# A change to a kernel

A Trainium2 kernel in raw Bass. Each change is traced through the code before it is run; then its result is given, and at the end why.

## The inputs

From the reference program:

~~~python
D_MODEL = 1024
BATCH = 1
SEQ = 256
DEPTH = 4
DEC_BATCH = 8
DEC_SEQ = 1
PAST_LEN = 256
PAGE_SIZE = 128
N_MIXERS = 3
N_RET_LAYERS = (DEPTH + 2) // 3
N_POOL_LAYERS = (DEPTH + 1) // 3
N_ATT_LAYERS = DEPTH // 3
RET_HEADS = 4
RET_DK = D_MODEL // RET_HEADS
RET_DV = 2 * D_MODEL // RET_HEADS
RET_CHUNK = 128
RET_IN = 2 * RET_HEADS * RET_DK + 2 * RET_HEADS * RET_DV
POOL_WINDOWS = (2, 4, 8, 16)
POOL_GROUPS = len(POOL_WINDOWS)
POOL_GW = D_MODEL // POOL_GROUPS
POOL_PREV = max(POOL_WINDOWS) - 1
ATT_GROUPS = ((128, 1), (512, 4), (2048, 16))
ATT_HEADS = 16
ATT_DH = D_MODEL // ATT_HEADS
ATT_IN = len(ATT_GROUPS) * 3 * ATT_HEADS * ATT_DH
FFN_HIDDEN = ((8 * D_MODEL + 3 * 256 - 1) // (3 * 256)) * 256
NORM_EPS = 1e-6
GN_EPS = 1e-5
NEG_INF = -1e30
kernel_name = 'hybrid_retention_pool_dilated_decoder_step'
_drawn_inputs = setup_inputs
def setup_inputs(seed: int = 0) -> dict:
    key = jax.random.key(seed)
    ks = jax.random.split(key, 16)
    d = D_MODEL
    def nrm(k, shape, scale=1.0):
        return jax.random.normal(k, shape, jnp.float32) * scale
    wb = [min(w, PAST_LEN) for (w, _) in ATT_GROUPS]
    return {
        'x_prompt': nrm(ks[0], (BATCH, SEQ, d)),
        'x_sample': nrm(ks[1], (DEC_BATCH, DEC_SEQ, d)),
        'state_ret': nrm(ks[2], (N_RET_LAYERS, DEC_BATCH, RET_HEADS, RET_DK, RET_DV)),
        'state_pool': nrm(ks[3], (N_POOL_LAYERS, DEC_BATCH, POOL_PREV, d)),
        'cache_kv_g0': nrm(ks[4], (N_ATT_LAYERS, DEC_BATCH, wb[0], 2, ATT_HEADS, ATT_DH)),
        'cache_kv_g1': nrm(ks[5], (N_ATT_LAYERS, DEC_BATCH, wb[1], 2, ATT_HEADS, ATT_DH)),
        'cache_kv_g2': nrm(ks[6], (N_ATT_LAYERS, DEC_BATCH, wb[2], 2, ATT_HEADS, ATT_DH)),
        'norm_gains': 1.0 + nrm(ks[7], (DEPTH, 4, d), 0.05),
        'w_in_ret': nrm(ks[8], (N_RET_LAYERS, d, RET_IN), d ** -0.5),
        'w_out_ret': nrm(ks[9], (N_RET_LAYERS, RET_HEADS * RET_DV, d), (RET_HEADS * RET_DV) ** -0.5),
        'w_grp_pool': nrm(ks[10], (N_POOL_LAYERS, POOL_GROUPS, POOL_GW, POOL_GW), POOL_GW ** -0.5),
        'scale_pool': 1.0 + nrm(ks[11], (N_POOL_LAYERS, d), 0.1),
        'w_in_attn': nrm(ks[12], (N_ATT_LAYERS, d, ATT_IN), d ** -0.5),
        'w_out_attn': nrm(ks[13], (N_ATT_LAYERS, d, d), d ** -0.5),
        'w_ffn_in': nrm(ks[14], (DEPTH, d, 2 * FFN_HIDDEN), d ** -0.5),
        'w_ffn_out': nrm(ks[15], (DEPTH, FFN_HIDDEN, d), FFN_HIDDEN ** -0.5),
    }
def setup_inputs(seed=0):
    import zlib
    import numpy as np
    out = dict(_drawn_inputs(seed))
    spreads = {}
    factors = {}
    for name, (base, spread) in spreads.items():
        noise = np.random.default_rng([zlib.crc32(name.encode()), seed]).standard_normal(out[name].shape)
        drawn = base * np.exp(spread * noise) if base else spread * noise
        out[name] = __import__('jax').numpy.asarray(drawn.astype(out[name].dtype))
    for name, factor in factors.items():
        out[name] = (out[name] * factor).astype(out[name].dtype)
    return out
~~~

## The kernel

This version passes the check below. Parts that the changes do not touch are left out, as marked.

~~~python
from contextlib import ExitStack
import numpy as np
import concourse.bass as bass
from concourse import mybir
F32 = mybir.dt.float32
F32R = mybir.dt.float32r
ALU = mybir.AluOpType
ACT = mybir.ActivationFunctionType
AX = mybir.AxisListType
P = 128
D = 1024
SEQ = 256
DECB = 8
T = SEQ + DECB
# ... lines 15 to 18 left out
RH, RDK, RDV = 4, 256, 512
# ... lines 20 to 24 left out
GAMMA = [1.0 - 2.0 ** (-5 - h) for h in range(RH)]
UC = 256
# ... lines 27 to 32 stand in the diff
    n = len(GROUPS) * AH
    return (2.0 ** (-8.0 * np.arange(1, n + 1) / n)).reshape(len(GROUPS), AH)
# ... lines 35 to 82 left out
def trunk(nc, io):
    (x_prompt, x_sample, state_ret, state_pool, cache0, cache1, cache2, gains_d, w_in_ret, w_out_ret,
     w_grp, scale_pool, w_in_attn, w_out_attn, w_ffn_in, w_ffn_out, t_base, t_ret, t_pool, t_att,
     y_prompt, y_sample, ret_p, ret_s, pool_p, pool_s, kv0_p, kv0_s, kv1_p, kv1_s, kv2_p, kv2_s) = io
# ... lines 87 to 90 left out
    where = {}
    for sub in range(N_SUB):
# ... lines 93 to 126 left out
    NU = len(units)
    size = [int(np.prod(u.shape[1:])) for u in units]
    on_pool = []
    for sub in range(N_SUB):
        end = where[sub + 1, "in"] if sub + 1 < N_SUB else NU
        whole = sub % 2 == 0 and sub // 2 % 3 == 0
        after = sub % 2 == 1 and sub // 2 % 3 == 0
# ... lines 134 to 138 left out
    for sub in range(N_SUB):
# ... lines 140 to 149 left out
    POOL_SUB, ATT_SUB = 2, 4
    def out_end(sub):
# ... lines 152 to 157 stand in the diff
    with ctx:
        def sb(name, shape, dt=F32, stack=ctx):
            return stack.enter_context(nc.sbuf_tensor(name, shape, dt))
        def sem(name):
            return ctx.enter_context(nc.semaphore(name))
        acc = ctx.enter_context(nc.psum_tensor("acc", [P, 4, 512], F32))
        mix = ctx.enter_context(nc.psum_tensor("mix", [P, 4, 512], F32))
# ... lines 165 to 174 left out
        std = sb("std", [P, T])
        rstd_post = sb("rstd_post", [P, T])
        rstd_pre = sb("rstd_pre", [P, T])
        warm = sb("warm", [P, 1])
        ident, ones = tbase[:, 0:P], tbase[:, P:2 * P]
        eps_rms, eps_gn = tbase[:, 2 * P:2 * P + 1], tbase[:, 2 * P + 1:2 * P + 2]
# ... lines 181 to 187 left out
        with ExitStack() as s:
            ro_hi = sb("ro_hi", [P, 16, T], F32R, s)
            ro_lo = sb("ro_lo", [P, 16, T], F32R, s)
            tret = sb("tret", [P, RET_TAB], F32, s)
            rq = sb("rq", [P, 2, 2, T], F32, s)
            rk = sb("rk", [P, 2, T], F32, s)
            rv = sb("rv", [P, 2, 2, T], F32, s)
            vrow = sb("vrow", [P, 2, RDV], F32, s)
            kz = sb("kz", [P, 2, RDK], F32, s)
# ... lines 197 to 209 stand in the diff
            pad = sb("pad", [P, 2, 2, 16 + SEQ], F32, s)
            wsum = sb("wsum", [P, 2, T], F32, s)
# ... lines 212 to 231 left out
        DT = tret[:, 0:RH * P].rearrange("p (h n) -> p h n", h=RH)
        XI = tret[:, RH * P:2 * RH * P].rearrange("p (h n) -> p h n", h=RH)
        zeta = tret[:, 2 * RH * P:2 * RH * P + RH]
# ... lines 235 to 241 stand in the diff
        dP, dst = sq[0:32, 6, 0:UC], sq[0:32, 7, 2 * P:2 * P + 4]
        dS = sq[:, 7, 0:64].rearrange("p (x b h) -> p x b h", x=2, b=DECB)
# ... lines 244 to 258 left out
        unit_done, half_done, acc_read = sem("unit_done"), sem("half_done"), sem("acc_read")
# ... lines 260 to 264 left out
        x_new, g_hi_ready, g_lo_ready = sem("x_new"), sem("g_hi_ready"), sem("g_lo_ready")
        x_squared, pre_summed = sem("x_squared"), sem("pre_summed")
# ... lines 267 to 281 stand in the diff
        g_silu = sem("g_silu")
        gn_sum, gn_mu, gn_cent, gn_sq, gn_sum2, gn_var, gn_std, gn_out = (
            sem("gn_sum"), sem("gn_mu"), sem("gn_cent"), sem("gn_sq"), sem("gn_sum2"), sem("gn_var"),
            sem("gn_std"), sem("gn_out"))
        ro_hi_ready, ro_lo_ready = sem("ro_hi_ready"), sem("ro_lo_ready")
# ... lines 287 to 343 left out
        def _(act):
            A = nc.scalar.activation
            def hi(u):
                if u >= NU:
                    return
                act.wait_ge(raw_landed[u % RAW], 16 * (u // RAW + 1))
                if u >= SPL:
                    act.wait_ge(unit_done, u - SPL + 1)
                A(w_hi[:, u % SPL, 0:size[u]], raw[:, u % RAW, 0:size[u]], ACT.Copy).then_inc(hi_split, 1)
# ... lines 353 to 373 left out
            def post_square(sub, p):
# ... lines 375 to 380 left out
                else:
                    A(warm[:], eps_rms, ACT.Sqrt)
                    for t in range(2):
# ... lines 384 to 387 left out
                        A(sq[:, 6 + t, :], acc[:, 2 * (pair % 2) + t, 0:T], ACT.Square,
                          scale=gains[:, 6 + t, 16:17] if sub == POOL_SUB else 1.0).then_inc(y_squared, 1)
            def post_std(sub):
                act.wait_ge(stat, 2 * sub + 2)
                A(std[:], mix[:, 0, 0:T], ACT.Sqrt, bias=eps_rms, scale=1.0 / D).then_inc(std_ready, 1)
                act.wait_ge(acc_read, pair_at[sub, "out"] + 4)
# ... lines 394 to 403 left out
            def ret_mixer(sub):
# ... lines 405 to 407 left out
                    act.wait_ge(unit_done, u0)
# ... lines 409 to 512 stand in the diff
                u0, uo = where[sub, "in"], where[sub, "out"]
                p0 = pair_at[sub, "in"]
                for j in range(KF // 2):
# ... lines 516 to 518 left out
                    act.wait_ge(acc_read, p0 + 2 * j + 1)
                    A(silu_gate[:, j % 2], gate[:, j % 2], ACT.Silu).then_inc(silu_done, 1)
                    hi(u0 + 2 * j + 3)
                    act.wait_ge(hid_ready, n + 1)
                    A(h_hi[:, 2 * j:2 * j + 2, :], hid[:, j % 2], ACT.Copy).then_inc(h_hi_ready, 1)
# ... lines 524 to 699 left out
        def _(dve):
# ... lines 701 to 706 left out
            def link(ins):
                dve.wait_ge(dve_step, mark(ins))
            def wide(ap, n):
                return ap.unsqueeze(1).broadcast_to([ap.shape[0], n, ap.shape[-1]])
# ... lines 711 to 736 left out
            def post_evac(sub, p, u):
                if p == 3:
                    dve.wait_ge(y_squared, 5 * sub + 3)
                    TT(sq[:, 0:2, :], sq[:, 0:2, :], sq[:, 4:6, :], ALU.add).then_inc(post_summed, 1)
                pair = pair_at[sub, "out"] + p
                if p < 3:
                    dve.wait_ge(unit_done, u + 1)
                if p == 3 or sub == POOL_SUB:
                    for t in range(2):
                        if p == 3:
                            dve.wait_ge(y_squared, 5 * sub + 4 + t)
                        dst, src = y[:, 2 * p + t, :], acc[:, 2 * (pair % 2) + t, 0:T]
                        if sub == POOL_SUB:
                            ins = TS(dst, src, gains[:, 2 * p + t, 16:17], None, ALU.mult)
                        else:
                            ins = nc.vector.tensor_copy(dst, src)
                    ins.then_inc(acc_read, 1)
                else:
                    nc.vector.tensor_copy(y[:, 2 * p:2 * p + 2, :], pair_bank(pair)).then_inc(acc_read, 1)
                if p == 2:
                    dve.wait_ge(y_squared, 5 * sub + 2)
                    link(TT(sq[:, 0:2, :], sq[:, 0:2, :], sq[:, 2:4, :], ALU.add))
# ... lines 759 to 800 left out
            pre_rest(0)
# ... lines 802 to 855 stand in the diff
                            dve.wait_ge(a_done, gh + 1)
# ... lines 857 to 896 stand in the diff
                for j in range(KF // 2):
# ... lines 898 to 901 left out
                    TT(gate[:, j % 2], pair_bank(p0 + 2 * j), wide(rstd_pre[:], 2), ALU.mult).then_inc(acc_read, 1)
# ... lines 903 to 906 left out
                    TT(up[:], pair_bank(p0 + 2 * j + 1), wide(rstd_pre[:], 2), ALU.mult).then_inc(acc_read, 1)
                    dve.wait_ge(acc_read, p0 + 2 * j + 2)
# ... lines 909 to 1078 left out
        def _(pool):
            TT = nc.gpsimd.tensor_tensor
            def lo(u):
# ... lines 1082 to 1084 left out
                TT(w_lo[:, u % SPL, 0:size[u]], raw[:, u % RAW, 0:size[u]],
                   w_hi[:, u % SPL, 0:size[u]].bitcast(F32), ALU.subtract).then_inc(lo_by_pool, 1)
            def ret_mixer(sub):
                r = ret_subs.index(sub)
# ... lines 1089 to 1110 stand in the diff
                for j in range(KF // 2):
                    lo(u0 + 2 * j + 2)
                    pool.wait_ge(h_hi_ready, (KF // 2) * lay + j + 1)
                    TT(h_lo[:, 2 * j:2 * j + 2, :], hid[:, j % 2], h_hi[:, 2 * j:2 * j + 2, :].bitcast(F32),
                       ALU.subtract).then_inc(h_lo_ready, 1)
# ... lines 1116 to 1146 left out
        def _(pe):
            MM, TR = nc.tensor.matmul, nc.tensor.transpose
            def proj(u, pair, x_hi, x_lo, ks, first=True, last=True, ready=None, at=0,
                     done=True, between=()):
                between = dict(enumerate(between))
                def part_over(j, k):
                    if k == len(ks) - 1 and ready is None and between.get(j):
                        between[j]()
                pe.wait_ge(hi_split, u + 1)
                if first and pair >= 2:
                    pe.wait_ge(acc_read, pair - 1)
                order = [(t, k) for t in range(2) for k in range(len(ks))]
                if ready is not None:
                    order = [(t, k) for k in range(len(ks)) for t in range(2)]
                for t, k in order:
                    if ready is not None and t == 0:
                        ready(ks[k])
                    o = (at + k) * UC + t * P
                    out, wh = acc[:, 2 * (pair % 2) + t, 0:T], w_hi[:, u % SPL, o:o + P]
                    MM(out, wh, x_hi[:, ks[k], :], start=first and k == 0, stop=False)
                    MM(out, wh, x_lo[:, ks[k], :], start=False, stop=False)
                    part_over(t, k)
                pe.wait_ge(lo_by_pool if on_pool[u] else lo_by_dve, lo_count[u])
                for t, k in order:
                    o = (at + k) * UC + t * P
                    ins = MM(acc[:, 2 * (pair % 2) + t, 0:T], w_lo[:, u % SPL, o:o + P], x_hi[:, ks[k], :],
                             start=False, stop=last and k == len(ks) - 1)
                    if t == 0:
                        part_over(2, k)
                if done:
                    ins.then_inc(unit_done, 1)
# ... lines 1178 to 1216 left out
            def column_sums(parts, signal):
                for j, (src, wait) in enumerate(parts):
                    if wait:
                        pe.wait_ge(*wait)
                    ins = MM(mix[:, 0, 0:T], ones, src, start=(j == 0), stop=(j == len(parts) - 1))
                ins.then_inc(signal, 1)
# ... lines 1223 to 1233 left out
            for k in range(KD):
# ... lines 1235 to 1239 left out
                TR(mix[:, k % 4, T:T + 17], sqf[0:17, D + k * P:D + (k + 1) * P], ident[0:17, 0:17])\
                    .then_inc(init_turned, 1)
# ... lines 1242 to 1285 stand in the diff
                            proj(ub + s, pb + s, g_hi, g_lo, KK, between=samples)
                        if s == 2:
                            pe.wait_ge(acc_read, pb + 2)
                            if gh:
                                pe.wait_ge(o_ready, 2 * gh)
# ... lines 1291 to 1294 left out
                            ins.then_inc(a_done, 1)
                        if s == 3:
# ... lines 1297 to 1309 stand in the diff
                            if h:
                                pe.wait_ge(st_updated, 32 * r + 8 * h)
                            for j, bank in enumerate((1, 3)):
                                for t in range(2):
                                    for c in range(2):
                                        TR(mix[:, bank, c * UC + t * P:c * UC + (t + 1) * P],
                                           rv[:, j, t, c * P:(c + 1) * P], ident)
# ... lines 1317 to 1327 stand in the diff
                                ins = MM(mix[:, 2 + kt, :], kz[:, 0, kt * P:(kt + 1) * P], vrow[:, 0, :],
                                         start=True, stop=True)
                            ins.then_inc(s0_done, 1)
# ... lines 1331 to 1333 left out
                            ins.then_inc(o_done, 1)
                            pe.wait_ge(s0_ready, gh + 1)
                            for kt in range(2):
# ... lines 1337 to 1343 stand in the diff
                                for kt in range(2):
                                    ins = MM(out, S0[:, kt, vt * P:(vt + 1) * P], q_xi[:, kt, :],
                                             start=False, stop=(kt == 1))
                            ins.then_inc(o_done, 1)
                            pe.wait_ge(o_done, 2 * gh + 2)
# ... lines 1349 to 1367 stand in the diff
                    for j in range(2):
                        if (p, j) == (3, 1):
                            proj_last(uo + 7, po + 3, ro_hi, ro_lo, list(range(8, 16)), first=False)
                        else:
                            proj(uo + 2 * p + j, po + p, ro_hi, ro_lo, list(range(8 * j, 8 * j + 8)),
                                 first=(j == 0), last=(j == 1))
            def ffn(sub):
                lay = sub // 2
                u0, uo = where[sub, "in"], where[sub, "out"]
                p0, po = pair_at[sub, "in"], pair_at[sub, "out"]
# ... lines 1378 to 1593 left out
~~~

## The check

Each version is built for the chip and then run in the instruction-level simulator with its race detector on. The run must end, and the outputs must be finite and agree with the reference within bounds. A version can fail by a data race, a semaphore race, a deadlock, NaN or inf, wrong values, a read of memory that it has not written, or a refusal by the build. The simulator fills memory that was never written with NaN and refuses most reads of bytes that still belong to an earlier tile. The race detector takes semaphore waits and drains, with what follows from them, as order. Queue order serves between TensorE's matmuls and transposes, except in the row-tile case below; on another engine it does not order a compute instruction's write after an earlier compute instruction's read, whatever the distance. It also counts as data races, when nothing orders them, two engines on one PSUM bank and 32-partition quadrant, reads included; two matmuls from different row tiles of one tiling mode into one bank and quadrant; and two Pool instructions in which different Q7 cores both read or both write the same 16 partitions, the cores being counted from each operand's start partition. A wait on an engine's compute instruction covers its earlier compute instructions. Most reads of SBUF or PSUM bytes last written under another tensor's name are refused, padding included.

## Change 1, to the kernel above

~~~diff
--- before.py
+++ after.py
@@ -27,6 +27,7 @@
 UMAX = 8 * UC
 RAW = 3
 SPL = 3
+ST = 5
 FO_K = ((0, 6), (6, 11), (11, 17), (17, 22))
 N_SUB = 2 * DEPTH
 def slopes():
@@ -152,6 +153,10 @@
         return where[sub + 1, "in"] if sub + 1 < N_SUB else NU
     def x_at(sub, k):
         return 5 * sub + (1, 2, 3, 3, 4, 4, 5, 5)[k]
+    def gn_cols(h, late=False):
+        if h < RH - 1:
+            return slice(0, T)
+        return slice(SEQ, T) if late else slice(0, SEQ)
     def gbase(sub):
         return KD * (sub - (1 if sub > POOL_SUB else 0))
     ctx = ExitStack()
@@ -197,13 +202,13 @@
             scoresT = sb("scoresT", [P, 2, P], F32, s)
             q_xi = sb("q_xi", [P, 2, P], F32, s)
             S0 = sb("S0", [P, 2, RDV], F32, s)
-            k_stack = sb("k_stack", [P, RDK], F32R, s)
             v_stack = sb("v_stack", [P, RDV], F32R, s)
-            k_one = sb("k_one", [P, 2, RDK], F32R, s)
+            sel = sb("sel", [P, DECB], F32R, s)
+            k_s = sb("k_s", [P, 2, 2, DECB], F32, s)
+            tq = sb("tq", [P, RDV], F32, s)
             gsq = sb("gsq", [P, 4, T], F32, s)
             grstd = sb("grstd", [P, T], F32, s)
-            st_in = sb("st_in", [P, 3, 2, RDV], F32, s)
-            st_out = sb("st_out", [P, 2, 2, RDV], F32, s)
+            st = sb("st", [P, ST, 2, RDV], F32, s)
         with ExitStack() as s:
             tpool = sb("tpool", [P, 4, T], F32, s)
             xn = sb("xn", [P, KD, T], F32, s)
@@ -235,7 +240,7 @@
         one_b = tret[:, 2 * RH * P + RH:RET_TAB]
         oT = y[:, :, :].rearrange("p (r v) t -> p r v t", r=2)
         gT = sq[:, :, :].rearrange("p (r v) t -> p r v t", r=2)
-        gstd, k_row = std, rstd_post[0:DECB, 0:RDK]
+        gstd = std
         av = sq[:, 0:2, :]
         akrow = sq[:, 4:6, 0:UC]
         dprod = sq[:, 2:4, 0:UC]
@@ -267,15 +272,14 @@
         silu_done, hid_ready = sem("silu_done"), sem("hid_ready")
         h_hi_ready, h_lo_ready = sem("h_hi_ready"), sem("h_lo_ready")
         tab_ret, stack_zeroed = sem("tab_ret"), sem("stack_zeroed")
-        st_landed = [sem(f"st_landed{i}") for i in range(3)]
-        st_stored = [sem(f"st_stored{i}") for i in range(2)]
-        k_one_ready, outer_done, st_updated, qs_done, os_ready = (
-            sem("k_one_ready"), sem("outer_done"), sem("st_updated"), sem("qs_done"), sem("os_ready"))
-        a_done, at_ready, tk_done, krow_ready, kz_ready = (
-            sem("a_done"), sem("at_ready"), sem("tk_done"), sem("krow_ready"), sem("kz_ready"))
-        tv_done, vrow_ready, k_stack_hi, k_stack_ready, v_stack_hi, v_stack_ready = (
-            sem("tv_done"), sem("vrow_ready"), sem("k_stack_hi"), sem("k_stack_ready"),
-            sem("v_stack_hi"), sem("v_stack_ready"))
+        st_landed = [sem(f"st_landed{i}") for i in range(ST)]
+        st_stored = [sem(f"st_stored{i}") for i in range(ST)]
+        st_scaled, sel_ready, vb_done, st_updated, t_first_ready, t_ready, qs_done, os_ready = (
+            sem("st_scaled"), sem("sel_ready"), sem("vb_done"), sem("st_updated"), sem("t_first_ready"),
+            sem("t_ready"), sem("qs_done"), sem("os_ready"))
+        a_done, at_ready, tk_done, kz_ready = sem("a_done"), sem("at_ready"), sem("tk_done"), sem("kz_ready")
+        tv_done, vrow_ready, v_stack_hi, v_stack_ready = (
+            sem("tv_done"), sem("vrow_ready"), sem("v_stack_hi"), sem("v_stack_ready"))
         s0_done, s0_ready, o_done, o_ready, s1_done, s1_ready, s1_stored = (
             sem("s0_done"), sem("s0_ready"), sem("o_done"), sem("o_ready"), sem("s1_done"),
             sem("s1_ready"), sem("s1_stored"))
@@ -409,104 +413,145 @@
                 act.dma_start(tret[:], t_ret).then_inc(tab_ret, 16)
                 def st_view(t, n):
                     return t[r, n % 8, n // 8].rearrange("(k p) v -> p k v", p=P)
-                def st_load(n):
-                    g = 32 * r + n
-                    act.dma_start(st_in[:, g % 3], st_view(state_ret, n)).then_inc(st_landed[g % 3], 16)
-                def st_move(n):
+                loaded, grown = [0], [0]
+                def load_to(end):
+                    for n in range(loaded[0], min(end, 32)):
+                        g = 32 * r + n
+                        if g >= ST:
+                            act.wait_ge(st_stored[g % ST], 16 * (g // ST))
+                        act.dma_start(st[:, g % ST], st_view(state_ret, n)).then_inc(st_landed[g % ST], 16)
+                        loaded[0] = n + 1
+                def scale_to(end):
+                    for n in range(grown[0], min(end, 32)):
+                        g = 32 * r + n
+                        act.wait_ge(st_landed[g % ST], 16 * (g // ST + 1))
+                        A(st[:, g % ST], st[:, g % ST], ACT.Copy, scale=GAMMA[n // 8]).then_inc(st_scaled, 1)
+                        grown[0] = n + 1
+                def t_first(n):
                     g = 32 * r + n
                     act.wait_ge(st_updated, g + 1)
-                    act.dma_start(st_view(ret_s, n), st_out[:, g % 2]).then_inc(st_stored[g % 2], 16)
-                    if n + 3 < 32:
-                        st_load(n + 3)
-                for n in range(3):
-                    st_load(n)
+                    if g:
+                        act.wait_ge(qs_done, g)
+                    b = n % 8
+                    A(tq[:], st[:, g % ST, 0, :], ACT.Copy, scale=rq[:, n // 8 % 2, 0, SEQ + b:SEQ + b + 1])\
+                        .then_inc(t_first_ready, 1)
+                def store(n):
+                    g = 32 * r + n
+                    act.wait_ge(st_updated, g + 1)
+                    act.dma_start(st_view(ret_s, n), st[:, g % ST]).then_inc(st_stored[g % ST], 16)
+                load_to(ST)
                 def sample_out(gh, par):
                     act.wait_ge(qs_done, 8 * (gh + 1))
                     A(oT[:, par, :, SEQ:T], mix[:, 0, 0:32].rearrange("p (v b) -> p v b", v=4), ACT.Copy,
                       scale=1.0 / 16).then_inc(os_ready, 1)
-                def gn_square(gh):
-                    act.wait_ge(gn_cent, gh + 1)
-                    A(gsq[:], oT[:, gh % 2], ACT.Square).then_inc(gn_sq, 1)
-                def gn_sqrt(gh):
-                    act.wait_ge(gn_var, gh + 1)
-                    A(gstd[:], mix[:, 0, 0:T], ACT.Sqrt, bias=eps_gn, scale=1.0 / RDV).then_inc(gn_std, 1)
-                def ro_split(gh):
-                    act.wait_ge(gn_out, gh + 1)
-                    h = gh % RH
-                    A(ro_hi[:, 4 * h:4 * h + 4, :], oT[:, gh % 2], ACT.Copy).then_inc(ro_hi_ready, 1)
+                def gn_square(h, late=False):
+                    cols = gn_cols(h, late)
+                    act.wait_ge(gn_cent, 5 * r + h + late + 1)
+                    A(gsq[:, :, cols], oT[:, h % 2, :, cols], ACT.Square).then_inc(gn_sq, 1)
+                def gn_sqrt(h, late=False):
+                    cols = gn_cols(h, late)
+                    act.wait_ge(gn_var, 5 * r + h + late + 1)
+                    A(gstd[:, cols], mix[:, h // 3, cols], ACT.Sqrt, bias=eps_gn, scale=1.0 / RDV)\
+                        .then_inc(gn_std, 1)
+                def ro_split(h, late=False):
+                    cols = gn_cols(h, late)
+                    act.wait_ge(gn_out, 5 * r + h + late + 1)
+                    A(ro_hi[:, 4 * h:4 * h + 4, cols], oT[:, h % 2, :, cols], ACT.Copy).then_inc(ro_hi_ready, 1)
+                def gate_out(pb, s, par):
+                    act.wait_ge(acc_read, pb + s + 1)
+                    g2 = gT[:, par, 2 * (s - 4):2 * (s - 4) + 2, :]
+                    A(g2, g2, ACT.Silu).then_inc(g_silu, 1)
                 for h in range(RH):
                     gh, par = RH * r + h, h % 2
                     ub = u0 + 6 * h
                     pb = pair_at[sub, "in"] + 6 * h
-                    for s in range(6):
-                        if s >= 4:
-                            act.wait_ge(acc_read, pb + s + 1)
-                            g2 = gT[:, par, 2 * (s - 4):2 * (s - 4) + 2, :]
-                            A(g2, g2, ACT.Silu).then_inc(g_silu, 1)
-                        if h and s < 4:
-                            st_move(8 * (h - 1) + 2 * s)
+                    for s in range(4):
+                        n = 8 * (h - 1) + 2 * s
+                        if h:
+                            load_to(n + 4)
                         if h or s:
                             hi(ub + s + 2)
-                        if h and s < 4:
-                            st_move(8 * (h - 1) + 2 * s + 1)
+                        if h:
+                            if s:
+                                t_first(n - 1)
+                            store(n)
+                            load_to(n + 5)
+                            t_first(n)
+                            store(n + 1)
+                            scale_to(n + 4)
                         if s == 3:
-                            act.wait_ge(tk_done, gh + 1)
-                            A(k_row, mix[0:DECB, 2, 0:RDK], ACT.Copy).then_inc(krow_ready, 1)
                             if h == 0:
                                 act.wait_ge(tab_ret, 16 * (r + 1))
+                                A(sel[:], one_b, ACT.Copy).then_inc(sel_ready, 1)
+                                scale_to(2)
+                            act.wait_ge(tk_done, gh + 1)
                             A(kz[:], mix[:, 1, :].rearrange("p (c k) -> p c k", c=2), ACT.Copy,
                               scale=zeta[:, h:h + 1]).then_inc(kz_ready, 1)
-                        if h and s == 3:
-                            sample_out(gh - 1, 1 - par)
-                        if s == 4:
-                            act.wait_ge(tv_done, gh + 1)
-                            A(vrow[:, :, 0:UC], mix[:, 1, :].rearrange("p (c k) -> p c k", c=2), ACT.Copy)
-                            A(vrow[:, :, UC:2 * UC], mix[:, 3, :].rearrange("p (c k) -> p c k", c=2), ACT.Copy)\
-                                .then_inc(vrow_ready, 1)
-                            if h == 0:
-                                act.wait_ge(stack_zeroed, r + 1)
-                            act.wait_ge(krow_ready, gh + 1)
-                            A(k_stack[0:8, :], k_row, ACT.Copy)
-                            A(k_stack[32:40, :], k_row, ACT.Copy).then_inc(k_stack_hi, 1)
-                            A(v_stack[0:8, :], mix[0:DECB, 2, :], ACT.Copy)
-                            A(v_stack[64:72, :], mix[0:DECB, 2, :], ACT.Copy).then_inc(v_stack_hi, 1)
-                            if h:
-                                gn_square(gh - 1)
-                        if s == 5:
-                            if h:
-                                gn_sqrt(gh - 1)
-                            act.wait_ge(s0_done, gh + 1)
-                            if gh:
-                                act.wait_ge(s1_stored, 16 * gh)
-                            A(S0[:], mix[:, 2:4, :], ACT.Copy).then_inc(s0_ready, 1)
-                            if h >= 2:
-                                act.wait_ge(ro_lo_ready, gh - 1)
-                            for c in range(2):
-                                act.wait_ge(o_done, 2 * gh + c + 1)
-                                A(oT[:, par, :, c * P:(c + 1) * P],
-                                  mix[:, 1 - c, :].rearrange("p (v n) -> p v n", v=4), ACT.Copy).then_inc(o_ready, 1)
-                            if h:
-                                ro_split(gh - 1)
-                            act.wait_ge(s1_ready, gh + 1)
-                            act.dma_start(ret_p[r, 0, h].rearrange("(k p) v -> p k v", p=P), S0[:])\
-                                .then_inc(s1_stored, 16)
+                    if h:
+                        t_first(8 * h - 1)
+                    hi(ub + 6)
+                    if h:
+                        sample_out(gh - 1, 1 - par)
+                        load_to(8 * h + 4)
+                        gn_square(h - 1)
+                    gate_out(pb, 4, par)
+                    act.wait_ge(tv_done, gh + 1)
+                    A(vrow[:, :, 0:UC], mix[:, 1, :].rearrange("p (c k) -> p c k", c=2), ACT.Copy)
+                    A(vrow[:, :, UC:2 * UC], mix[:, 3, :].rearrange("p (c k) -> p c k", c=2), ACT.Copy)\
+                        .then_inc(vrow_ready, 1)
+                    if h == 0:
+                        act.wait_ge(stack_zeroed, r + 1)
+                    A(v_stack[0:8, :], mix[0:DECB, 2, :], ACT.Copy).then_inc(v_stack_hi, 1)
+                    hi(ub + 7)
+                    if h:
+                        load_to(8 * h + 5)
+                        gn_sqrt(h - 1)
+                    act.wait_ge(s0_done, gh + 1)
+                    if gh:
+                        act.wait_ge(s1_stored, 16 * gh)
+                    A(S0[:], mix[:, 2:4, :], ACT.Copy).then_inc(s0_ready, 1)
+                    if h >= 2:
+                        act.wait_ge(ro_lo_ready, 5 * r + h - 1)
+                    for c in range(2):
+                        act.wait_ge(o_done, 2 * gh + c + 1)
+                        A(oT[:, par, :, c * P:(c + 1) * P],
+                          mix[:, 1 - c, :].rearrange("p (v n) -> p v n", v=4), ACT.Copy).then_inc(o_ready, 1)
+                    gate_out(pb, 5, par)
+                    act.wait_ge(s1_ready, gh + 1)
+                    act.dma_start(ret_p[r, 0, h].rearrange("(k p) v -> p k v", p=P), S0[:]).then_inc(s1_stored, 16)
+                    if h:
+                        ro_split(h - 1)
+                    scale_to(8 * h + 3)
                 gh = RH * r + 3
                 uo = where[sub, "out"]
                 for b in range(DECB):
-                    st_move(24 + b)
-                    if b % 4 == 3:
-                        hi(uo + 2 + b // 4)
+                    n = 24 + b
+                    if b == 1:
+                        hi(uo + 2)
+                    if b == 5:
+                        hi(uo + 3)
+                    if b:
+                        t_first(n - 1)
+                    if b == 3:
+                        gn_square(3)
+                    if b == 6:
+                        gn_sqrt(3)
+                    store(n)
+                    load_to(n + 4)
+                    scale_to(n + 3)
+                t_first(31)
+                ro_split(3)
                 sample_out(gh, 1)
-                gn_square(gh)
-                gn_sqrt(gh)
-                ro_split(gh)
+                gn_square(3, True)
+                gn_sqrt(3, True)
+                ro_split(3, True)
                 for p, ahead in enumerate(((4,), (5,), (6, 7), (8, 9))):
                     for j in ahead:
                         hi(uo + j)
                     post_square(sub, p)
                 act.wait_ge(s1_stored, 16 * RH * (r + 1))
-                for j in range(2):
-                    act.wait_ge(st_stored[j], 16 * 16 * (r + 1))
+                for j in range(ST):
+                    act.wait_ge(st_stored[j], 16 * ((32 * (r + 1) - j + ST - 1) // ST))
                 post_std(sub)
             def ffn(sub):
                 lay = sub // 2
@@ -802,54 +847,63 @@
             def ret_mixer(sub):
                 r = ret_subs.index(sub)
                 u0 = where[sub, "in"]
-                def one_key(n):
+                def update(n):
                     g, b = 32 * r + n, n % 8
-                    if b == 0:
-                        dve.wait_ge(k_stack_ready, RH * r + n // 8 + 1)
-                    if g >= 2:
-                        dve.wait_ge(outer_done, g - 1)
-                    TS(k_one[:, g % 2, :], k_stack[:].bitcast(F32), one_b[:, b:b + 1], None, ALU.mult)\
-                        .then_inc(k_one_ready, 1)
-                def update(n):
-                    g = 32 * r + n
-                    dve.wait_ge(outer_done, g + 1)
-                    dve.wait_ge(st_landed[g % 3], 16 * (g // 3 + 1))
-                    if g >= 2:
-                        dve.wait_ge(st_stored[g % 2], 16 * (g // 2))
-                    STT(st_out[:, g % 2], st_in[:, g % 3], GAMMA[n // 8], mix[:, 2:4, :], ALU.mult, ALU.add)\
-                        .then_inc(st_updated, 1)
-                def gn_first(gh):
-                    o = oT[:, gh % 2]
-                    dve.wait_ge(o_ready, 2 * gh + 2)
-                    dve.wait_ge(os_ready, gh + 1)
-                    TT(gsq[:, 0:2, :], o[:, 0:2, :], o[:, 2:4, :], ALU.add).then_inc(gn_sum, 1)
-                def gn_center(gh):
-                    o = oT[:, gh % 2]
-                    dve.wait_ge(gn_mu, gh + 1)
-                    STT(o, wide(mix[:, 0, 0:T], 4), -1.0 / RDV, o, ALU.mult, ALU.add).then_inc(gn_cent, 1)
-                    dve.wait_ge(gn_sq, gh + 1)
-                    TT(gsq[:, 0:2, :], gsq[:, 0:2, :], gsq[:, 2:4, :], ALU.add).then_inc(gn_sum2, 1)
-                def gn_last(gh):
-                    o = oT[:, gh % 2]
-                    dve.wait_ge(gn_std, gh + 1)
-                    link(nc.vector.reciprocal(grstd[:], gstd[:]))
-                    link(TT(o, o, wide(grstd[:], 4), ALU.mult))
-                    dve.wait_ge(g_silu, 2 * gh + 2)
-                    TT(o, o, gT[:, gh % 2], ALU.mult).then_inc(gn_out, 1)
+                    dve.wait_ge(vb_done, g + 1)
+                    dve.wait_ge(st_scaled, g + 1)
+                    for kt in range(2):
+                        ins = STT(st[:, g % ST, kt, :], mix[:, 2 + g % 2, :], k_s[:, n // 8 % 2, kt, b:b + 1],
+                                  st[:, g % ST, kt, :], ALU.mult, ALU.add)
+                    ins.then_inc(st_updated, 1)
+                def t_last(n):
+                    g, b = 32 * r + n, n % 8
+                    dve.wait_ge(t_first_ready, g + 1)
+                    STT(tq[:], st[:, g % ST, 1, :], rq[:, n // 8 % 2, 1, SEQ + b:SEQ + b + 1], tq[:],
+                        ALU.mult, ALU.add).then_inc(t_ready, 1)
+                def gn_first(h, late=False):
+                    o, cols = oT[:, h % 2], gn_cols(h, late)
+                    dve.wait_ge(o_ready, 2 * (RH * r + h) + 2)
+                    if h < 3 or late:
+                        dve.wait_ge(os_ready, RH * r + h + 1)
+                    TT(gsq[:, 0:2, cols], o[:, 0:2, cols], o[:, 2:4, cols], ALU.add).then_inc(gn_sum, 1)
+                def gn_center(h, late=False):
+                    cols = gn_cols(h, late)
+                    o = oT[:, h % 2, :, cols]
+                    dve.wait_ge(gn_mu, 5 * r + h + late + 1)
+                    STT(o, wide(mix[:, h // 3, cols], 4), -1.0 / RDV, o, ALU.mult, ALU.add).then_inc(gn_cent, 1)
+                def gn_second(h, late=False):
+                    cols = gn_cols(h, late)
+                    dve.wait_ge(gn_sq, 5 * r + h + late + 1)
+                    TT(gsq[:, 0:2, cols], gsq[:, 0:2, cols], gsq[:, 2:4, cols], ALU.add).then_inc(gn_sum2, 1)
+                def gn_inverse(h, late=False):
+                    cols = gn_cols(h, late)
+                    dve.wait_ge(gn_std, 5 * r + h + late + 1)
+                    link(nc.vector.reciprocal(grstd[:, cols], gstd[:, cols]))
+                def gn_last(h, late=False):
+                    cols = gn_cols(h, late)
+                    o = oT[:, h % 2, :, cols]
+                    link(TT(o, o, wide(grstd[:, cols], 4), ALU.mult))
+                    dve.wait_ge(g_silu, 2 * (RH * r + h) + 2)
+                    TT(o, o, gT[:, h % 2, :, cols], ALU.mult).then_inc(gn_out, 1)
                 for h in range(RH):
                     gh, par = RH * r + h, h % 2
                     ub, pb = u0 + 6 * h, pair_at[sub, "in"] + 6 * h
-                    for s in range(6):
-                        if h and s < 4:
-                            n = 8 * (h - 1) + 2 * s
-                            if s == 0:
-                                one_key(n)
-                                one_key(n + 1)
-                            update(n)
-                            update(n + 1)
+                    def evac(s):
                         dst = (rq[:, par], rk[:], rv[:, 0], rv[:, 1], gT[:, par, 0:2, :], gT[:, par, 2:4, :])[s]
                         dve.wait_ge(unit_done, ub + s + 1)
                         TT(dst, pair_bank(pb + s), wide(rstd_pre[:], 2), ALU.mult).then_inc(acc_read, 1)
+                    for s in range(4):
+                        if h:
+                            n = 8 * (h - 1) + 2 * s
+                            update(n)
+                            if s:
+                                t_last(n - 1)
+                            update(n + 1)
+                            t_last(n)
+                        evac(s)
+                        if s == 1:
+                            dve.wait_ge(acc_read, pb + 2)
+                            nc.vector.tensor_copy(k_s[:, par], rk[:, :, SEQ:T])
                         if s == 2:
                             if h == 0:
                                 dve.wait_ge(tab_ret, 16 * (r + 1))
@@ -857,40 +911,54 @@
                             TT(q_xi[:], rq[:, par, :, P:2 * P], wide(XI[:, h, :], 2), ALU.mult)
                             TT(scoresT[:], mix[:, 1, 0:2 * P].rearrange("p (c n) -> p c n", c=2),
                                wide(DT[:, h, :], 2), ALU.mult).then_inc(at_ready, 1)
-                        if h and s < 3:
-                            one_key(n + 2)
-                            one_key(n + 3)
-                        if s == 4:
-                            if h:
-                                gn_first(gh - 1)
-                            dve.wait_ge(k_stack_hi, gh + 1)
-                            TT(k_stack[64:72, :], k_row, k_stack[0:8, :].bitcast(F32), ALU.subtract)
-                            TT(k_stack[96:104, :], k_row, k_stack[0:8, :].bitcast(F32), ALU.subtract)\
-                                .then_inc(k_stack_ready, 1)
-                            dve.wait_ge(v_stack_hi, gh + 1)
-                            TT(v_stack[32:40, :], mix[0:DECB, 2, :], v_stack[0:8, :].bitcast(F32), ALU.subtract)
-                            TT(v_stack[96:104, :], mix[0:DECB, 2, :], v_stack[0:8, :].bitcast(F32), ALU.subtract)\
-                                .then_inc(v_stack_ready, 1)
-                            if h:
-                                gn_center(gh - 1)
-                        if s == 5:
-                            if h:
-                                gn_last(gh - 1)
-                            dve.wait_ge(s1_done, gh + 1)
-                            STT(S0[:], S0[:], GAMMA[h] ** P, mix[:, 2:4, :], ALU.mult, ALU.add)\
-                                .then_inc(s1_ready, 1)
-                gh = RH * r + 3
-                one_key(24)
-                for b in range(DECB):
-                    if b < 7:
-                        one_key(25 + b)
-                    update(24 + b)
-                gn_first(gh)
-                gn_center(gh)
-                gn_last(gh)
-                uo = where[sub, "out"]
+                    if h:
+                        t_last(8 * h - 1)
+                        gn_first(h - 1)
+                        gn_center(h - 1)
+                    evac(4)
+                    if h:
+                        gn_second(h - 1)
+                    dve.wait_ge(v_stack_hi, gh + 1)
+                    TT(v_stack[32:40, :], mix[0:DECB, 2, :], v_stack[0:8, :].bitcast(F32), ALU.subtract)\
+                        .then_inc(v_stack_ready, 1)
+                    if h:
+                        gn_inverse(h - 1)
+                    evac(5)
+                    dve.wait_ge(s1_done, gh + 1)
+                    STT(S0[:], S0[:], GAMMA[h] ** P, mix[:, 2:4, :], ALU.mult, ALU.add).then_inc(s1_ready, 1)
+                    if h:
+                        gn_last(h - 1)
+                gn_first(3)
+                update(24)
+                update(25)
+                t_last(24)
+                gn_center(3)
+                update(26)
+                t_last(25)
+                update(27)
+                gn_second(3)
+                t_last(26)
+                update(28)
+                t_last(27)
+                update(29)
+                t_last(28)
+                update(30)
+                gn_inverse(3)
+                t_last(29)
+                update(31)
+                t_last(30)
+                gn_last(3)
+                t_last(31)
+                gn_first(3, True)
+                gn_center(3, True)
+                gn_second(3, True)
+                gn_inverse(3, True)
+                gn_last(3, True)
+                dve.wait_ge(ro_hi_ready, 5 * r + 5)
+                TT(ro_lo[:, 12:16, SEQ:T], oT[:, 1, :, SEQ:T], ro_hi[:, 12:16, SEQ:T].bitcast(F32), ALU.subtract)\
+                    .then_inc(ro_lo_ready, 1)
                 for p in range(4):
-                    post_evac(sub, p, uo + (2, 3, 5, 7)[p])
+                    post_evac(sub, p, where[sub, "out"] + (2, 3, 5, 7)[p])
             def ffn(sub):
                 lay = sub // 2
                 u0, uo, p0 = where[sub, "in"], where[sub, "out"], pair_at[sub, "in"]
@@ -1089,22 +1157,21 @@
                 u0 = where[sub, "in"]
                 if r:
                     pool.wait_ge(unit_done, u0)
-                nc.gpsimd.memset(k_stack[:].bitcast(F32), 0.0)
                 nc.gpsimd.memset(v_stack[:].bitcast(F32), 0.0).then_inc(stack_zeroed, 1)
-                def ro_lo_part(gh):
-                    h = gh % RH
-                    pool.wait_ge(ro_hi_ready, gh + 1)
-                    TT(ro_lo[:, 4 * h:4 * h + 4, :], oT[:, gh % 2], ro_hi[:, 4 * h:4 * h + 4, :].bitcast(F32),
-                       ALU.subtract).then_inc(ro_lo_ready, 1)
+                def ro_lo_part(h):
+                    cols = gn_cols(h)
+                    pool.wait_ge(ro_hi_ready, 5 * r + h + 1)
+                    TT(ro_lo[:, 4 * h:4 * h + 4, cols], oT[:, h % 2, :, cols],
+                       ro_hi[:, 4 * h:4 * h + 4, cols].bitcast(F32), ALU.subtract).then_inc(ro_lo_ready, 1)
                 for h in range(RH):
                     for s in range(6):
                         lo(u0 + 6 * h + s + 2)
                         if h and s == 5:
-                            ro_lo_part(RH * r + h - 1)
+                            ro_lo_part(h - 1)
                 for j in range(8):
                     lo(where[sub, "out"] + j + 2)
                     if j == 1:
-                        ro_lo_part(RH * r + 3)
+                        ro_lo_part(3)
             def ffn(sub):
                 lay = sub // 2
                 u0 = where[sub, "in"]
@@ -1242,44 +1309,55 @@
             def ret_mixer(sub):
                 r = ret_subs.index(sub)
                 u0 = where[sub, "in"]
-                def outer(n):
+                def spread(n):
                     g, gh = 32 * r + n, RH * r + n // 8
-                    if n % 8 == 0:
+                    b = n % 8
+                    if b == 0:
+                        pe.wait_ge(sel_ready, r + 1)
                         pe.wait_ge(v_stack_ready, gh + 1)
                         pe.wait_ge(s1_ready, gh + 1)
+                    if g > 1:
+                        pe.wait_ge(st_updated, g - 1)
+                    MM(mix[:, 2 + g % 2, :], sel[:, b:b + 1].broadcast_to([P, P]), v_stack[:],
+                       start=True, stop=True).then_inc(vb_done, 1)
+                def query(n):
+                    g, gh, b = 32 * r + n, RH * r + n // 8, n % 8
+                    if b == 0:
                         pe.wait_ge(o_ready, 2 * gh + 2)
-                    pe.wait_ge(k_one_ready, g + 1)
-                    if g:
-                        pe.wait_ge(st_updated, g)
-                    for kt in range(2):
-                        ins = MM(mix[:, 2 + kt, :], k_one[:, g % 2, kt * P:(kt + 1) * P], v_stack[:],
+                    pe.wait_ge(t_ready, g + 1)
+                    for vt in range(4):
+                        ins = MM(mix[:, 0, vt * 8 + b:vt * 8 + b + 1], tq[:, vt * P:(vt + 1) * P], ones[:, 0:1],
                                  start=True, stop=True)
-                    ins.then_inc(outer_done, 1)
-                def query(n):
-                    g, b = 32 * r + n, n % 8
-                    pe.wait_ge(st_updated, g + 1)
-                    for vt in range(4):
-                        for kt in range(2):
-                            ins = MM(mix[:, 0, vt * 8 + b:vt * 8 + b + 1],
-                                     st_out[:, g % 2, kt, vt * P:(vt + 1) * P],
-                                     rq[:, (n // 8) % 2, kt, SEQ + b:SEQ + b + 1], start=(kt == 0), stop=(kt == 1))
                     ins.then_inc(qs_done, 1)
                 def sample(n):
-                    if n % 8:
-                        query(n - 1)
-                    outer(n)
-                def gn_mean(gh):
-                    pe.wait_ge(os_ready, gh + 1)
-                    column_sums([(gsq[:, 0, :], (gn_sum, gh + 1)), (gsq[:, 1, :], None)], gn_mu)
-                def gn_variance(gh):
-                    pe.wait_ge(gn_cent, gh + 1)
-                    column_sums([(gsq[:, 0, :], (gn_sum2, gh + 1)), (gsq[:, 1, :], None)], gn_var)
+                    if n % 8 >= 2:
+                        query(n - 2)
+                    spread(n)
+                def gn_sum_of(h, late, wait, signal):
+                    cols = gn_cols(h, late)
+                    pe.wait_ge(wait, 5 * r + h + late + 1)
+                    for j in range(2):
+                        ins = MM(mix[:, h // 3, cols], ones, gsq[:, j, cols], start=(j == 0), stop=(j == 1))
+                    ins.then_inc(signal, 1)
+                def gn_mean(h, late=False):
+                    if h < 3 or late:
+                        pe.wait_ge(os_ready, RH * r + h + 1)
+                    gn_sum_of(h, late, gn_sum, gn_mu)
+                def gn_variance(h, late=False):
+                    pe.wait_ge(gn_cent, 5 * r + h + late + 1)
+                    gn_sum_of(h, late, gn_sum2, gn_var)
                 for h in range(RH):
                     gh, par = RH * r + h, h % 2
                     ub, pb = u0 + 6 * h, pair_at[sub, "in"] + 6 * h
                     for s in range(6):
                         n = 8 * (h - 1) + 2 * s
-                        samples = (lambda: sample(n), None, lambda: sample(n + 1)) if h and s < 4 else ()
+                        samples = ()
+                        if h and s < 4:
+                            samples = (lambda: sample(n), None, lambda: sample(n + 1))
+                        elif h and s == 4:
+                            samples = (lambda: query(8 * h - 1), None, lambda: gn_mean(h - 1))
+                        elif h:
+                            samples = (lambda: gn_variance(h - 1),)
                         if h == 0 and s == 0:
                             proj_two(sub)
                         elif h or s > 1:
@@ -1297,13 +1375,11 @@
                             pe.wait_ge(at_ready, gh + 1)
                             for kt in range(2):
                                 for c in range(2):
-                                    TR(mix[:, 1, c * UC + kt * P:c * UC + (kt + 1) * P],
-                                       rk[:, kt, c * P:(c + 1) * P], ident)
+                                    ins = TR(mix[:, 1, c * UC + kt * P:c * UC + (kt + 1) * P],
+                                             rk[:, kt, c * P:(c + 1) * P], ident)
+                            ins.then_inc(tk_done, 1)
                             if h:
-                                query(n + 1)
-                            for kt in range(2):
-                                ins = TR(mix[0:DECB, 2, kt * P:(kt + 1) * P], rk[:, kt, SEQ:T], ident)
-                            ins.then_inc(tk_done, 1)
+                                query(n)
                         if s == 4:
                             pe.wait_ge(acc_read, pb + 4)
                             pe.wait_ge(kz_ready, gh + 1)
@@ -1317,11 +1393,7 @@
                                     ins = TR(mix[0:DECB, 2, j * UC + t * P:j * UC + (t + 1) * P],
                                              rv[:, j, t, SEQ:T], ident)
                             ins.then_inc(tv_done, 1)
-                            if h:
-                                gn_mean(gh - 1)
                         if s == 5:
-                            if h:
-                                gn_variance(gh - 1)
                             pe.wait_ge(vrow_ready, gh + 1)
                             pe.wait_ge(v_stack_ready, gh + 1)
                             for kt in range(2):
@@ -1337,7 +1409,7 @@
                                 ins = MM(mix[:, 2 + kt, :], kz[:, 1, kt * P:(kt + 1) * P], vrow[:, 1, :],
                                          start=True, stop=True)
                             if h:
-                                pe.wait_ge(gn_std, gh)
+                                pe.wait_ge(gn_std, 5 * r + h)
                             for vt in range(4):
                                 out = mix[:, 0, vt * P:(vt + 1) * P]
                                 MM(out, vrow[:, 1, vt * P:(vt + 1) * P], scoresT[:, 1, :], start=True, stop=False)
@@ -1349,19 +1421,22 @@
                             pe.sem_inc(s1_done, 1)
                 uo, po = where[sub, "out"], pair_at[sub, "out"]
                 first_half, pieces = list(range(8)), (list(range(8, 12)), list(range(12, 16)))
-                pe.wait_ge(ro_lo_ready, RH * r + 2)
-                for p in range(2):
-                    n = 24 + 4 * p
-                    proj(uo + p, po + p, ro_hi, ro_lo, first_half, last=False,
-                         between=(lambda: sample(n), lambda: sample(n + 1), lambda: sample(n + 2)))
-                    sample(n + 3)
-                query(31)
-                pe.wait_ge(ro_lo_ready, RH * r + 3)
-                proj(uo + 2, po, ro_hi, ro_lo, pieces[0], first=False, last=False, done=False)
-                gn_mean(RH * r + 3)
-                proj(uo + 3, po + 1, ro_hi, ro_lo, pieces[0], first=False, last=False, done=False)
-                gn_variance(RH * r + 3)
-                pe.wait_ge(ro_lo_ready, RH * r + 4)
+                pe.wait_ge(ro_lo_ready, 5 * r + 2)
+                def second(n, part):
+                    sample(n)
+                    part(3)
+                proj(uo, po, ro_hi, ro_lo, first_half, last=False,
+                     between=(lambda: sample(24), lambda: second(25, gn_mean), lambda: sample(26)))
+                sample(27)
+                proj(uo + 1, po + 1, ro_hi, ro_lo, first_half, last=False,
+                     between=(lambda: sample(28), lambda: second(29, gn_variance), lambda: sample(30)))
+                sample(31)
+                pe.wait_ge(ro_lo_ready, 5 * r + 3)
+                proj(uo + 2, po, ro_hi, ro_lo, pieces[0], first=False, last=False, done=False,
+                     between=(lambda: query(30), None, lambda: query(31)))
+                proj(uo + 3, po + 1, ro_hi, ro_lo, pieces[0], first=False, last=False, done=False,
+                     between=(lambda: gn_mean(3, True), None, lambda: gn_variance(3, True)))
+                pe.wait_ge(ro_lo_ready, 5 * r + 5)
                 for p in range(2):
                     proj(uo + 2 + p, po + p, ro_hi, ro_lo, pieces[1], first=False, at=4)
                 for p in (2, 3):
~~~

### Trace

1. The diff in order.
- `ST = 5` and `gn_cols` split head 3's group norm into columns 0:256 and 256:264.
- Buffers: `k_stack`, `k_one`, `st_in`, `st_out` go; `sel`, `k_s`, `tq`, `st` (5 slots) come.
- `k_row` on `rstd_post` goes.
- Semaphores: five `st_landed`, five `st_stored`, and `st_scaled`, `sel_ready`, `vb_done`, `t_first_ready`, `t_ready` are new.
- ACT: `load_to`, `scale_to`, `t_first` and `store` replace `st_move`; gate and group-norm steps move.
- DVE: `update` works in place in `st`; `t_last`, the `k_s` copy and group-norm pieces are new.
- Pool: one memset goes; the `ro_lo` counts become 5 per layer.
- PE: `spread` writes bank 2 or 3 by parity; `query` takes `tq` and `ones`; `between` carries more work.

2. Space. `st` is 5*2*512*4 = 20480 bytes. `st_in` was 12288 and `st_out` 8192, the same sum. `k_stack` and `k_one` give back 1024 + 2048; `sel`, `k_s`, `tq` take 32 + 128 + 2048. The total of these buffers shrinks by 864 bytes.

3. Does `spread` read only written rows? The Pool memset covers all of `v_stack`. ACT writes rows 0:8, and DVE writes 32:40 after `v_stack_hi`. PE waits `v_stack_ready`. `sel` is written in full before `sel_ready`. Rows 64:72 and 96:104 stay zero, so hi plus lo is summed once. The stationary operand has free step 0; TensorE takes it from an element step along the partition. That closes.

4. Can banks 2 and 3 clash? `spread(g)` waits `st_updated >= g - 1`, so `update(g-2)`, the last reader of that bank, is finished. `update(g-1)` reads the other bank. Head 1, g=8: `s1_ready >= 2` and `st_updated >= 7` both precede it. At s == 4 the transposes wait `st_updated >= 8h`. Closed.

5. `tq` has one slot. `t_first(g)` waits `qs_done >= g`, so `query(g-1)` has read `tq`. `t_last(g)` waits `t_first_ready >= g+1`, and `query(g)` waits `t_ready >= g+1`. Closed for `tq`.

6. Is an `st` slot free of readers when `load_to` refills it? After `update(g)`, slot g%5 has three readers: the store DMA, `t_first(g)` on ACT (kt 0), and `t_last(g)` on DVE (kt 1). The load waits only `act.wait_ge(st_stored[g % ST], 16 * (g // ST))`, which covers the DMA reader. The other two need an earlier ACT wait.
 ACT queue, r=0, h=1:
 - before the heads: `load_to(5)` issues loads 0 to 4;
 - s=0, n=0: `load_to(4)` nothing; `hi(ub+2)`; `store(0)` after `st_updated >= 1`; `load_to(5)` nothing; `t_first(0)` with no `qs_done` wait as g=0; `store(1)` after `st_updated >= 2`; `scale_to(4)` on landed loads;
 - s=1, n=2: the first call is `load_to(6)`, which issues load 5 into slot 0 after `st_stored[0] >= 16`.
 DVE queue, s=0: `update(0)`, `update(1)`, `t_last(0)`, `evac(0)`. The latest DVE signal ACT has awaited is `st_updated >= 2`, from `update(1)`, which stands before `t_last(0)`.

7. Could a PE path order them? `update(1)` needs `vb_done >= 2`. `spread(1)` is preceded by no query, because `n % 8 >= 2` is false for 1. `query(0)`, the instruction that waits `t_ready >= 1`, sits in `sample(2)`, in the s=1 projection. ACT first waits on its `qs_done` in `t_first(1)`, later than load 5. `hi(ub+2)` precedes `t_first(0)`, and `hi(ub+3)` follows the load. `st_stored[0]` comes from `store(0)`, issued before `t_first(0)`. No path remains: the DMA write of `st[:, 0]` and DVE's read of `st[:, 0, 1, :]` are unordered.

8. Middle trip, h=1, s=2, n=4. `load_to(8)` issues load 7 into slot 2. The preceding `t_first(2)` waited `qs_done >= 2`, covering `t_last` up to 1. `store(3)` waited `st_updated >= 4`, but DVE runs `update(3)` before `t_last(2)`. Open again. The second call, `load_to(9)`, issues load 8 into slot 3 after `t_first(3)` (`qs_done >= 3`, states up to 2) and `store(4)` (`st_updated >= 5`). DVE runs `update(4)` and then `t_last(3)`: open too.

9. Last trip, tail. At n=26, `t_first(25)` waits `qs_done >= 25`, covering `t_last(24)`; then `load_to(30)` loads 29 into slot 4, that of state 24. Closed there, so the fault belongs to the head loop.

10. Does anything hang before that? For h=1, s=1: PE runs `query(0)` after `t_last(0)`, which needs only `t_first(0)`; then `spread(2)`, `update(2)`. ACT's `t_first(1)` waits `query(0)`, and `store(2)` waits `update(2)`. No circle. At s == 3 `query(n)` needs `t_last(6)`, which DVE issues before `evac(3)`, and ACT issues `t_first(6)` before its `tk_done` wait. Progress holds.

11. Final stores: `(32 - j + 4)//5` gives 7, 7, 6, 6, 6, summing to 32. Group-norm counts reach 5 per layer. `ro_lo_ready` gets four increments from Pool and one from DVE; the DVE one waits `ro_hi_ready >= 5r+5`, but nothing printed links it to Pool's fourth before PE's wait for 5, which needs the full count anyway. Head 3's norm uses bank 1, away from the queries in bank 0.

12. Weighing. Operands, space, banks 2 and 3, and `tq` close. The refill of an `st` slot against `t_last` does not: it first appears at load 5 against `t_last(0)` and repeats through the head loop. In time the store's latency would probably hide it and leave the values right, but the detector goes by waits. The forecast is a data race on `st`.

Verdict before the run: it fails with a data race (chance of passing: 7 in 100).

### Result

The version failed with a data race.

~~~text
RaceCondition: Single-core race (core 0)
WRITE(st) without proper synchronization with prior op READ(st) which is Activation instruction #49, but this WRITE is only synchronized with Activation instructions through #41. The current op is SDMA packets on HWDGE queue of Activation (qActDynamicHW) engines 0,1,2,3,4,5,6,7,8,9,10,11,12,13,14,15 (#14 on engine 0).
Prior Instruction I-695 : ACT Activation wait:S[st_updated]>=1 out=[dt.float32@tq_set:[[512, 128], [1, 512]]] in=[dt.float32@st_set:[[5120, 128], [1, 512]], 0, dt.float32@rq_set+256:[[1056, 128], [1, 1]], 0] func=ActivationFunctionType.Copy  update:S[t_first_ready]++1
Current Instruction I-701 : ACT DMACopy wait:S[st_stored0]>=16 out=[dt.float32@st_set:[[5120, 128], [512, 2], [1, 512]]] in=[dt.float32@in_state_ret_dram_set+2621440:[[512, 128], [65536, 2], [1, 512]]] queue=qActDynamicHW mode=Copy oob_is_err=True cce_op=AluOpType.bypass single_packet=False ant_dge_precooked=True  update:S[st_landed0]+=16
~~~

## Trying a fix

Step 6 found it: I-701 is load 5 into `st[:, 0]`, waiting only `st_stored0 >= 16`. I-695, ACT #49, is `t_first(0)`'s read; ACT's synchronization reaches only #41. `t_last(0)` is equally open. Waiting `t_ready >= g - ST + 1` covers both readers.

~~~diff
--- before.py
+++ after.py
@@ -420,4 +420,5 @@
                         if g >= ST:
                             act.wait_ge(st_stored[g % ST], 16 * (g // ST))
+                            act.wait_ge(t_ready, g - ST + 1)
                         act.dma_start(st[:, g % ST], st_view(state_ret, n)).then_inc(st_landed[g % ST], 16)
                         loaded[0] = n + 1
~~~

`t_last(g-5)` signals `t_ready` after waiting for `t_first(g-5)`, so one wait orders both reads before every refill. The new risk is a deadlock. At loads 5, 6, 7, 8, at 11 and 12, and at tail loads 29 to 31, ACT has already issued the needed `t_first`, and DVE's updates before that `t_last` were awaited by a store. Counts run on over layers. A second, hidden race in the moved group norm remains the main doubt. Chance of passing: 83 in 100.

The patched version passed the check.

The run confirms that one wait on `t_ready` orders both readers before each refill, and that no deadlock or hidden second fault shows in the simulator; the patched version was not run on a chip. The patch cures the fault. It gives up the overlap of a refill with the old state's `t_last`. At loads 11, 12, 19, 20, 27 and 28 (`sample_out`) and 29 to 31 (`t_first`) of the first layer, earlier `qs_done` waits already gave that order.

## Why change 1 failed

The rule that decides the case is that an earlier ACT instruction does not by itself order a DMA issued from ACT. The message shows it, and the Trainium skill's PSUM page agrees: the sequencer waits only for dispatch of earlier engine instructions, not for completion. A chip therefore has the same missing order and could feed new state into `tq`; the store's latency would likely hide it.

Before the change, `st_in` was read by `update` alone, and `st_move` awaited `st_updated` before it refilled the slot. `st_out` was written by DVE, which waited for `st_stored` and for `outer_done`, and PE issues the slot's old `query` ahead of that `outer`.

The trace in hindsight. The forecast before the first run, a data race on `st`, was right, and steps 6 and 7 decided it. Step 6 listed "`t_first(g)` on ACT (kt 0)" as needing a wait, but steps 7 and 12 followed only `t_last`; the reported reader is `t_first(0)`. That is an omission, as the `t_last` pair is open too. Steps 8 and 9 hold: loads 7 and 8 are open, and load 29 is closed. Step 3 rests on the unprinted contents behind `one_b`. The patched version, differing by one wait, settles the doubts on banks, progress and the `ro_lo_ready` count for the simulator.

To carry over. When a load buffer and a store buffer are merged into one in-place ring, list every reader of a slot, compute reads issued after the store on the DMA's own engine included, and check that a wait, direct or through later work, orders the refill after each, not only after the store.
